# A change to a kernel

A Trainium2 kernel in raw Bass. Each change is traced through the code before it is run; then its result is given, and at the end why.

## The inputs

From the reference program:

~~~python
D_MODEL = 1024
BATCH = 1
SEQ = 256
DEPTH = 1
GRID_W = 64
CTX_LEN = 256
HEAD_DIM = 64
ROPE_THETA = 10000.0
NORM_EPS = 1e-6
Q_BLOCK = 128
DIFF_HEADS = 4
DIFF_V_DIM = 2 * HEAD_DIM
DIFF_WIDTH = DIFF_HEADS * DIFF_V_DIM
GQA_Q_HEADS = 8
GQA_KV_HEADS = 2
GQA_GROUP = GQA_Q_HEADS // GQA_KV_HEADS
GQA_WIDTH = GQA_Q_HEADS * HEAD_DIM
MIX_WIDTH = DIFF_WIDTH + GQA_WIDTH
GQA_KV_WIDTH = GQA_KV_HEADS * HEAD_DIM
IN_COLS = 3 * DIFF_WIDTH + GQA_WIDTH + 2 * GQA_KV_WIDTH
_IN_SPLITS = (DIFF_WIDTH, 2 * DIFF_WIDTH, 3 * DIFF_WIDTH,
              3 * DIFF_WIDTH + GQA_WIDTH, 3 * DIFF_WIDTH + GQA_WIDTH + GQA_KV_WIDTH)
PEER_HEADS = 8
PEER_N_KEYS = 128
PEER_N_EXPERTS = PEER_N_KEYS * PEER_N_KEYS
PEER_QUERY_DIM = 256
PEER_HALF = PEER_QUERY_DIM // 2
PEER_TOPK = 16
PEER_CHUNK = 128
DEPTH_2 = 2
MIX_WIDTH_2 = D_MODEL
FOURIER_WIDTH = MIX_WIDTH_2 // 2
N_HEADS = (MIX_WIDTH_2 - FOURIER_WIDTH) // HEAD_DIM
N_KV_HEADS = 2
KV_GROUP = N_HEADS // N_KV_HEADS
BLOCK = 128
def setup_inputs(seed=0):
    out = dict(first_inputs(seed))
    for name, value in second_inputs(seed + 1).items():
        if name != "x":
            out[name + "_2"] = value
    return out
def setup_inputs(seed=0):
    import zlib
    import numpy as np
    out = dict(_drawn_inputs(seed))
    spreads = {}
    factors = {'norm1_g': 8.0,
     'norm2_g': 8.0,
     'diff_lq1': 8.0,
     'diff_lq2': 3.224,
     'diff_subln_g': 7.713,
     'gqa_q_norm_g': 8.0,
     'gqa_k_norm_g': 8.0,
     'peer_wq': 3.511,
     'peer_subkeys': 3.488,
     'peer_u': 3.946,
     'peer_v': 3.521,
     'norm1_2': 3.694,
     'b_fourier_2': 3.774,
     'q_norm_2': 8.0,
     'k_norm_2': 8.0,
     'sink_2': 8.0,
     'g_fourier_out_2': 6.167,
     'g_attn_out_2': 5.327,
     'norm2_2': 5.524,
     'conv_b_2': 5.462}
    for name, (base, spread) in spreads.items():
        noise = np.random.default_rng([zlib.crc32(name.encode()), seed]).standard_normal(out[name].shape)
        drawn = base * np.exp(spread * noise) if base else spread * noise
        out[name] = __import__('jax').numpy.asarray(drawn.astype(out[name].dtype))
    for name, factor in factors.items():
        out[name] = (out[name] * factor).astype(out[name].dtype)
    return out
~~~

## The kernel

This version passes the check below. Parts that the changes do not touch are left out, as marked.

~~~python
from contextlib import ExitStack
import numpy as np
import concourse.bass as bass
from concourse import mybir
F32 = mybir.dt.float32
F32R = mybir.dt.float32r
U32 = mybir.dt.uint32
ALU = mybir.AluOpType
ACT = mybir.ActivationFunctionType
AX = mybir.AxisListType
P = 128
D = 1024
S = 256
NC = S // P
KD = D // P
# ... lines 16 to 61 left out
def slot_end(j):
    return max(p for p, (i, q) in enumerate(PIECE_AT) if i <= j) + 1
# ... lines 64 to 118 left out
def program(nc, x, ctx, const, lpar, b1w, wq, sk, uv, lw, out):
    with ExitStack() as stack:
# ... lines 121 to 125 left out
        with nc.sbuf_tensor("arena", [P, 82 * 256], F32) as arena, nc.sbuf_tensor("hT", [P, KD, S], F32) as hT, \
# ... lines 127 to 190 left out
        orow = area(40, NC, 1024)
        oT = area(48, KD, P)
        head_sq = [area(52, 4, P), area(60, 4, P)]
        g1b = fg2[:, :]
# ... lines 195 to 284 left out
        sq_done, var_ready, root_done = sem("sq_done"), sem("var_ready"), sem("root_done")
# ... lines 286 to 295 left out
        pt_done, pt_act, pv_done, pv_out = (sem(n) for n in ("pt_done", "pt_act", "pv_done", "pv_out"))
        gd_ready, gb_done, gb_out = sem("gd_ready"), sem("gb_done"), sem("gb_out")
        o_tile, o_out, wo_used, wo_out = sem("o_tile"), sem("o_out"), sem("wo_used"), sem("wo_out")
        g1_in, n2_done, n2_act, n2_dve = sem("g1_in"), sem("n2_done"), sem("n2_act"), sem("n2_dve")
        first_q, first_q_out, first_s, first_ids = sem("first_q"), sem("first_q_out"), sem("first_s"), sem("first_ids")
        row_done, row_out = sem("row_done"), sem("row_out")
# ... lines 302 to 337 left out
        def transposes(pe, g0, tiles, off=0, base=0):
            for i, blocks in enumerate(tiles):
                g = g0 + i
                tile_free(pe, g, off)
                for j, b in enumerate(blocks):
                    last = nc.tensor.transpose(ps[:, base + g % TB, j * P:(j + 1) * P], b, ident)
                last.then_inc(tile_done, 1)
        def leave(eng, ops, g0, parity, off=0, base=0):
            for i, parts in enumerate(ops):
# ... lines 347 to 350 left out
                for dst, lo, hi, scale, bias in parts:
                    src = ps[:, base + g % TB, lo:hi]
                    if parity == 0:
                        if bias is not None:
                            last = nc.scalar.activation(dst, src, ACT.Identity, bias=bias, scale=scale)
                        elif scale is not None:
# ... lines 357 to 359 left out
                    elif bias is not None:
                        last = nc.vector.tensor_scalar(dst, src, scale, bias, ALU.mult, ALU.add)
                    elif scale is not None:
# ... lines 363 to 400 left out
        IN_AT = [(b, q) for b, n in enumerate(IN_PIECES) for q in range(n)]
# ... lines 402 to 418 left out
        def ops_qk():
            return ([[(kT[:, k, :], 0, 512, None, None)] for k in range(5)]
                    + [[(qT[:, k, :], i * S, i * S + S, None, None) for i, k in enumerate(pair)] for pair in QPAIRS])
# ... lines 422 to 435 left out
        def buffers_free(act, l, p):
            if p >= 2 + PIECES:
                act.wait_ge(piece_used, l * PL + p - PIECES + 1)
            elif l == 0 and p < 2:
                act.wait_ge(pair_free, NS + TOPK * (STAGES - 1) + 12)
            elif l == 0:
                act.wait_ge(l_half, 2)
            elif p < 2:
# ... lines 444 to 446 left out
        def weight_high(act, l, *pieces):
            for p in pieces:
# ... lines 449 to 451 left out
                elif q == 0 or l == 0 and p == 2:
# ... lines 453 to 498 left out
        def units():
            return [(c, t) for c in range(NC) for t in UNIT_HEADS[c]]
        def act_pt(act, m):
            act.wait_ge(pt_done, m + 1)
            if m >= 2:
                act.wait_ge(pv_done, m - 1)
            for s in range(1 if units()[m][1] < DIFF else 2):
                last = nc.scalar.activation(PT[:, m % 2, s, :], ps[:, 4 + s, :], ACT.Copy)
            last.then_inc(pt_act, 1)
        def act_rows(act, m):
            c, t = units()[m]
            act.wait_ge(pv_done, m + 1)
            src = ps[:, 6, 256 * (m % 2):256 * (m % 2) + P]
            if t < DIFF:
                last = nc.scalar.activation(orow[:, c, t * P:(t + 1) * P], src, ACT.Copy, scale=rz4[:, m % 4, 0:1])
            else:
                for s in range(2):
                    last = nc.scalar.activation(orow[:, c, t * P + s * HD:t * P + (s + 1) * HD],
                                                src[:, s * HD:(s + 1) * HD], ACT.Copy, scale=rz4[:, m % 4, s:s + 1])
            last.then_inc(pv_out, 1)
        def heads_norm1(dve, V, run, variance, newton, rotate, cos1, sin1, rt, piece):
            dve.wait_ge(sq_done, 2)
# ... lines 521 to 542 left out
        def _(sp):
            head = CO["lam"][0]
            sp.dma_start(cst[:, 0:head], const[:, 0:head]).then_inc(const_in, 16)
            def b1_used(n):
# ... lines 547 to 549 left out
                elif n in IN_SLOT:
# ... lines 551 to 553 left out
            def l_used(l, j):
                if j == 3:
                    sp.wait_ge(yt_done, l * 2 + 2)
                elif j == 4:
# ... lines 558 to 564 left out
            for n in range(B1_SLOTS):
# ... lines 566 to 572 left out
                if n == MOD_A + 1:
                    sp.dma_start(cst[:, head:CW], const[:, head:CW]).then_inc(const2_in, 16)
                    sp.dma_start(g1b, const[:, CW:CW + D]).then_inc(g1_in, 16)
# ... lines 576 to 592 left out
                    load_layer(0, j)
            for l in range(LAYERS):
                for j in range(RING, LSLOTS):
                    l_used(l, j - RING)
                    load_layer(l, j)
                for j in range(RING if l + 1 < LAYERS else 0):
                    l_used(l, LSLOTS - RING + j)
                    load_layer(l + 1, j)
            for i in range(4):
                c, part = i % 2, slice((i // 2) * 512, (i // 2 + 1) * 512)
                sp.wait_ge(dn_out, 4 * LAYERS - 3 + i)
                sp.dma_start(out[c * P:(c + 1) * P, part], xr[:, c, part]).then_inc(out_done, 16)
            sp.wait_ge(out_done, 64)
        @block.gpsimd
        def _(pool):
            nc.gpsimd.memset(sil2[:, :, 2:4], 0.0).then_inc(fills, 1)
            nc.gpsimd.memset(zero, 0.0).then_inc(fills, 1)
            nc.gpsimd.memset(ones, 1.0).then_inc(fills, 1)
            def gather(n, c, k, at):
                pool.sem_inc(pool_passed, 1)
                pool.indirect_dma_start(pairs_at[at], None, uv,
                                        bass.IndirectOffsetOnAxis(ap=ids[:, c, k:k + 1], axis=0))\
                    .then_inc(pair_in[at], 16)
            def stage(n, c):
                pool.wait_ge(ids_ready, n + 1)
                pool.sem_inc(pool_passed, 1)
                for k in range(TOPK):
                    pool.wait_ge(pair_free, TOPK * n + k + 1)
                    gather(n, c, k, k)
# ... lines 622 to 628 stand in the diff
                elif at == 4:
                    pool.wait_ge(mod_used, 1)
                elif at == 6:
                    pool.wait_ge(mod_used, MOD_C)
                elif at == 13:
                    pool.wait_ge(q_done, 1)
                gather(0, 0, k, at)
            pool.wait_ge(ids_ready, 2)
            pool.sem_inc(pool_passed, 1)
            for k in range(TOPK):
                pool.wait_ge(pair_free, NS + FIRST_SLOTS.index(k) + 1)
                gather(1, 1, k, k)
            with pool.Fori(1, PH) as i:
                stage(i * 2, 0)
                stage(i * 2 + 1, 1)
        @block.tensor
        def _(pe):
            pe.wait_ge(const_in, 16)
            def mod_rows(i, bank):
                n = i + IN1 + OUT1
                wait_slot(pe, n)
                for k in range(KD):
                    last = nc.tensor.matmul(ps[0:2, bank, :], sil2[:, k, 0:2], slot(n)[:, k, :],
                                            start=(k == 0), stop=(k == KD - 1))
                last.then_inc(mod_used, 1)
            def mod_cols(i, bank):
                pe.wait_ge(modrow_out, i + 1 if i < MOD_A else i + 1 - MOD_B)
                for jj in range(4):
                    last = nc.tensor.matmul(ps[:, bank, 2 * jj:2 * jj + 2], mod_row(i)[:, jj * P:(jj + 1) * P],
# ... lines 658 to 707 left out
            for p, (b, q) in enumerate(IN_AT):
# ... lines 709 to 712 left out
                elif q == 0 and b == 2:
                    pe.wait_ge(proj_act, 2)
                elif q == 0 and b == 3:
                    pe.wait_ge(proj_dve, 2)
                elif q == 0 and b == 4:
# ... lines 718 to 743 left out
            def scores(m):
                c, t = units()[m]
# ... lines 746 to 752 left out
            def turn(m):
                c, t = units()[m]
                pe.wait_ge(probs_ready, m + 1)
                if m >= 1:
                    pe.wait_ge(pt_act, m)
                for s in range(1 if t < DIFF else 2):
                    src = Pd[:, m % 2, :] if t < DIFF else E[:, m % 2, s, :]
                    for kc in range(4):
                        last = nc.tensor.transpose(ps[:, 4 + s, kc * P:(kc + 1) * P], src[:, kc * P:(kc + 1) * P], ident)
                last.then_inc(pt_done, 1)
            def values(m):
                c, t = units()[m]
                pe.wait_ge(pt_act, m + 1)
                if m >= 2:
                    pe.wait_ge(pv_out, m - 1)
                at = 256 * (m % 2)
                if t < DIFF:
                    for kc in range(4):
                        last = nc.tensor.matmul(ps[:, 6, at:at + P], PT[:, m % 2, 0, kc * P:(kc + 1) * P],
                                                vrow[:, kc, t * P:(t + 1) * P], start=(kc == 0), stop=(kc == 3))
                else:
                    for s in range(2):
                        for kc in range(4):
                            last = nc.tensor.matmul(ps[:, 6, at + s * HD:at + (s + 1) * HD],
                                                    PT[:, m % 2, s, kc * P:(kc + 1) * P],
                                                    vrow[:, kc, 512 + s * HD:512 + (s + 1) * HD],
                                                    start=(kc == 0), stop=(kc == 3))
                last.then_inc(pv_done, 1)
            def turned(c, blocks, bank):
                for k in blocks:
                    last = nc.tensor.transpose(ps[:, bank, (k % 4) * P:(k % 4 + 1) * P], orow[:, c, k * P:(k + 1) * P], ident)
                last.then_inc(o_tile, 1)
            def out_sums(n, bank, *steps):
                wait_slot(pe, OUT_AT + n)
                for i in steps:
                    k = OUT_ORDER[i]
                    last = nc.tensor.matmul(ps[:, bank, :], oT[:, k, :], out_weight(n, k), start=(i == 0),
                                            stop=(i == KD - 1), skip_group_check=True)
                if KD - 1 in steps:
                    last.then_inc(wo_used, 1)
            pe.wait_ge(const2_in, 16)
            pe.wait_ge(sil4_ready, 2)
            pe.wait_ge(proj_act, 10)
# ... lines 796 to 802 stand in the diff
                if m >= 1:
                    values(m - 1)
                if m in MODB_UNIT:
                    i = MODB_UNIT.index(m) + 1
                    pe.wait_ge(mod_out, MOD_A + i)
                    mod_total(i, MODB_BANK[i - 1])
                if m == 10:
                    pe.wait_ge(pv_out, 8)
                    pe.wait_ge(mod_out, MOD_A + 5)
                    turned(0, range(4, KD), 7)
                elif m == 11:
                    pe.wait_ge(rows_ready, 2)
                    pe.wait_ge(o_out, 1)
# ... lines 816 to 834 stand in the diff
            def norm2_tiles(c, banks):
                pe.wait_ge(rows_ready, 3 + 2 * c)
                for k in range(KD):
                    last = nc.tensor.transpose(ps[:, banks[k // 4], (k % 4) * P:(k % 4 + 1) * P],
                                               xn2[c][:, k * P:(k + 1) * P], ident)
                    if k % 4 == 3:
                        last.then_inc(n2_done, 1)
            def queries(c, bank):
                for s in range(2):
                    for i in range(KD):
                        k = i // 2 + 4 * (i % 2)
                        if s == 0:
                            pe.wait_ge(n2_dve if i % 2 else n2_act, 4 * c + i // 2 + 1)
                        last = nc.tensor.matmul(ps[:, bank, s * P:(s + 1) * P], wqb[:, k, s * P:(s + 1) * P],
                                                hT[:, k, c * P:(c + 1) * P], start=(i == 0), stop=(i == KD - 1))
                return last
            def key_sums(c):
                for s in range(2):
                    at = (2 * c + s) * NKEY
                    last = nc.tensor.matmul(ps[:, 1, at:at + NKEY], qTs[:, s, c * P:(c + 1) * P], skT[:, s, :],
                                            start=True, stop=True)
                return last
            def back_to_rows(c, banks):
                for half, bank in enumerate(banks):
                    for k in range(4):
                        last = nc.tensor.transpose(ps[:, bank, k * P:(k + 1) * P],
                                                   hT[:, 4 * half + k, c * P:(c + 1) * P], ident)
                    last.then_inc(row_done, 1)
            def cleared(*banks):
                for b in banks:
# ... lines 865 to 878 stand in the diff
            cleared(4, 5)
# ... lines 880 to 885 stand in the diff
            queries(1, 3).then_inc(q_done, 1)
            pe.wait_ge(q_out, 1)
            pe.wait_ge(topk_read, 1)
            key_sums(1).then_inc(s_done, 1)
            back_to_rows(1, (0, 2))
            pe.wait_ge(row_out, 2)
            mod_cols(MOD_A + MOD_B, 7)
            mod_rows(MOD_A + MOD_B + 1, 6)
            def keys(h):
                pe.wait_ge(wq_in, 16 * h + 16)
                for s in range(2):
                    for k in range(KD):
                        last = nc.tensor.matmul(ps[:, 0, s * S:(s + 1) * S], wqb[:, k, s * P:(s + 1) * P], hT[:, k, :],
                                                start=(k == 0), stop=(k == KD - 1))
                last.then_inc(q_done, 1)
                pe.wait_ge(q_out, h + 1)
                pe.wait_ge(topk_read, 2 * h)
                for c in range(NC):
                    for s in range(2):
                        at = (2 * c + s) * NKEY
                        key = skT[:, 2 * h + s, :] if isinstance(h, int) else \
                            skT[:, bass.ds(2 * h + s, 1), :].rearrange("p a n -> p (a n)")
                        last = nc.tensor.matmul(ps[:, 1, at:at + NKEY], qTs[:, s, c * P:(c + 1) * P], key,
                                                start=True, stop=True)
                last.then_inc(s_done, 1)
            def experts(n, c, close=False, at=range(TOPK)):
                for k in range(TOPK):
                    pe.wait_ge(diag_ready, TOPK * n + k + 1)
                    for b in range(2):
# ... lines 915 to 940 left out
            for l in range(LAYERS):
# ... lines 942 to 973 left out
                def rows_by(p0, w, banks, high, rest, g0=None, only=None):
                    kp = PIECE // w
                    for q in only or range(KD // kp):
                        if g0 is not None:
                            pe.wait_ge(lo_out, l * S_TILES + g0 + (q + 1) * kp)
                        products(p0 + q, [
                            (ps[:, banks[c], 0:w], high[:, q * kp + kk, c * P:(c + 1) * P],
# ... lines 981 to 1059 left out
                def turned(m):
                    pe.wait_ge(l_exp, l * 8 + m + 1)
                    if m >= 2:
                        pe.wait_ge(l_pto, l * 8 + m - 1)
                    for g in range(2):
                        for kc in range(NC):
                            at = (2 * g + kc) * P
                            last = nc.tensor.transpose(ps[:, 6 + m % 2, at:at + P], E2[:, m % 2, at:at + P], ident)
                    last.then_inc(l_pt, 1)
# ... lines 1069 to 1090 left out
                for m in range(8):
# ... lines 1092 to 1095 left out
                    elif m == 3:
                        mix_tiles(0)
                    elif m == 4:
# ... lines 1099 to 1109 left out
                    turned(m)
# ... lines 1111 to 1154 left out
        def _(act):
# ... lines 1156 to 1161 left out
            def squares(rows, acc, j0, n=NC, waste=junk):
                for j in range(n):
                    ins = nc.scalar.activation(waste, rows[:, j, :], ACT.Square, accum_out=acc[:, j0 + j:j0 + j + 1])
# ... lines 1165 to 1168 left out
            def mod_row_out(i, bank):
# ... lines 1170 to 1175 left out
                elif i >= 2:
# ... lines 1177 to 1183 left out
            act.sem_inc(sq_done, 1)
# ... lines 1185 to 1205 left out
            def rows_out(b, j):
# ... lines 1207 to 1209 left out
                elif b == 1:
                    nc.scalar.activation(gkraw[:, j, :], src[:, 0:128], ACT.Copy)
                    nc.scalar.activation(vrow[:, j, 512:640], src[:, 128:256], ACT.Copy).then_inc(proj_act, 1)
                elif b == 2:
                    nc.scalar.activation(gqraw[:, j - 2, :], src, ACT.Copy).then_inc(proj_act, 1)
                else:
                    nc.scalar.activation(vrow[:, j, 0:512], src, ACT.Copy).then_inc(proj_act, 1)
            for j in range(2):
                rows_out(0, j)
            in_high(act, 7, 8)
            act.wait_ge(in_used, in_end(1))
            for j in range(4):
                rows_out(1, j)
            in_high(act, 9, 10, 11)
            act.wait_ge(in_used, in_end(2))
            for j in (2, 3):
                rows_out(2, j)
            act.wait_ge(proj_act, 8)
            nc.scalar.activation(sqk, gkraw, ACT.Square)
            nc.scalar.activation(sqq, gqraw, ACT.Square).then_inc(sq_done, 1)
            in_high(act, 12)
            roots(24, 2)
            in_high(act, 13, 14, 15, 16, 17)
            act.wait_ge(lam_sum, 1)
            nc.scalar.activation(lam[:, 0:2], lam[:, 2:4], ACT.Exp).then_inc(lam_exp, 1)
            act.wait_ge(in_used, IP)
            for j in range(4):
                rows_out(4, j)
            leave(act, ops_qk(), T_QK, 0, base=TURN_BANK)
            act.wait_ge(tile_done, T_BASE)
            def heads_in(call, blocks, bank, gain=1.0):
# ... lines 1241 to 1247 stand in the diff
                for s in range(2):
# ... lines 1249 to 1254 stand in the diff
                    act_pt(act, m - 1)
                if m == 8:
                    act.wait_ge(pv_out, 7)
                    nc.scalar.activation(head_sq[0], orow[:, 0, 0:512].rearrange("p (h d) -> p h d", d=P), ACT.Square)\
                        .then_inc(sq_done, 1)
                elif m == 10:
                    roots(4, 3)
                elif m == 11:
# ... lines 1263 to 1276 stand in the diff
                    nc.scalar.activation(hT[:, k, c * P:(c + 1) * P], ps[:, 0, k * P:(k + 1) * P], ACT.Identity,
                                         bias=modc[:, 24 + k, 0:1], scale=sc2[:, k:k + 1]).then_inc(n2_act, 1)
            def rows_in(c, banks):
                for half, bank in enumerate(banks):
                    act.wait_ge(row_done, 2 * c + half + 1)
                    nc.scalar.activation(hrow[:, c, half * 512:(half + 1) * 512], ps[:, bank, :], ACT.Copy)\
                        .then_inc(row_out, 1)
            def queries_in(c, bank, done, out_done):
                act.wait_ge(done, 1)
# ... lines 1286 to 1295 stand in the diff
            norm2_in(1)
            queries_in(1, 3, q_done, q_out)
            rows_in(1, (0, 2))
            mod_row_out(MOD_A + MOD_B + 1, 6)
            def query_out(h):
                act.wait_ge(q_done, h + 1)
                act.wait_ge(s_done, h)
                nc.scalar.activation(qTs[:, :, :], ps[:, 0, :].rearrange("p (s n) -> p s n", s=2), ACT.Copy)\
                    .then_inc(q_out, 1)
            def softmax(n, c):
                act.wait_ge(best_ready, n + 1)
                nc.scalar.activation(prob[:, c, :], best[:, c, :], ACT.Exp, bias=pz[:, c, 0:1],
                                     accum_out=pz[:, c, 1:2]).then_inc(prob_done, 1)
            def experts(n, c, ends=ENDS):
                for g, end in enumerate(ends):
                    start = ends[g - 1] if g else 0
                    act.wait_ge(dots_ready, TOPK * n + end)
                    part = slice(start, end)
                    nc.scalar.activation(gel[:, c, part], dots[:, c, part], ACT.Gelu).then_inc(gelu_done, 1)
                    act.wait_ge(w_ready, GROUPS * n + g + 1)
                    for k in range(start, end):
                        act.wait_ge(pair_free, TOPK * n + k - 3 + NS)
                        nc.scalar.activation(diag[:, k % 4, :], ident, ACT.Copy, scale=wts[:, c, k:k + 1])\
                            .then_inc(diag_ready, 1)
            query_out(1)
            softmax(0, 0)
            softmax(1, 1)
            experts(0, 0)
            with act.Fori(0, PH - 2) as i:
# ... lines 1325 to 1335 left out
            def squares_of(c):
                act.wait_ge(wo_out, 6 + 2 * c)
                chain.run(nc.scalar.activation(sqx[:, c, :], xr[:, c, :], ACT.Square, accum_out=ss[:, c:c + 1]))
                act.sem_inc(sq_done, 1)
# ... lines 1340 to 1342 left out
            for l in range(LAYERS):
# ... lines 1344 to 1348 left out
                else:
# ... lines 1350 to 1352 left out
                    act.sem_inc(sq_done, 1)
# ... lines 1354 to 1358 left out
                for b in range(3):
                    if b == 1:
                        weight_high(act, l, 5, 6, 7)
                    for c in range(NC):
# ... lines 1363 to 1369 left out
                        elif b == 1:
# ... lines 1371 to 1375 left out
                    if b == 1:
                        act.wait_ge(lproj_out, l * 6 + 4)
                        nc.scalar.activation(sqk2, kraw2, ACT.Square)
                        nc.scalar.activation(sqq2, qraw2, ACT.Square).then_inc(sq_done, 1)
# ... lines 1380 to 1382 left out
                def mix_square(c, half):
                    return nc.scalar.activation(junk_l, mixr[:, c, half * 512:(half + 1) * 512], ACT.Square,
# ... lines 1385 to 1430 left out
                mix_square(1, 1).then_inc(sq_done, 1)
# ... lines 1432 to 1436 left out
                act.sem_inc(sq_done, 1)
# ... lines 1438 to 1472 left out
        def _(dve):
# ... lines 1474 to 1518 left out
            dve.wait_ge(sq_done, 1)
# ... lines 1520 to 1526 left out
            def mod_bias(i, bank):
                dve.wait_ge(modcol_done, i + 1)
                if MOD_A <= i < MOD_A + 2:
                    dve.wait_ge(g1_in, 16)
                    half = g1b[:, (i - MOD_A) * 512:(i - MOD_A + 1) * 512]
# ... lines 1532 to 1603 left out
                    dve.wait_ge(exp_done, 2 * (m - 2) + 2)
                run(V.tensor_reduce(nmx[:, m % 2, :], ps[:, 2 * (m % 2):2 * (m % 2) + 2, :], AX.X, ALU.max))
                V.tensor_scalar(nmx[:, m % 2, :], nmx[:, m % 2, :], -(HD ** -0.5), None, ALU.mult).then_inc(mx_ready, 1)
            def attn_probs(m):
                c, t = units()[m]
                dve.wait_ge(exp_done, 2 * m + 2)
                if m >= 4:
                    dve.wait_ge(pv_out, m - 3)
                r = rz4[:, m % 4, :]
                run(V.reciprocal(r, zs[:, m % 2, :]))
                if t < DIFF:
                    run(V.scalar_tensor_tensor(rzl, r[:, 1:2], zs[:, m % 2, 0:1], lam[:, 3:4], ALU.mult, ALU.mult))
                    if m >= 2:
                        dve.wait_ge(pt_done, m - 1)
                    V.scalar_tensor_tensor(Pd[:, m % 2, :], E[:, m % 2, 1, :], rzl, E[:, m % 2, 0, :], ALU.mult, ALU.add)\
                        .then_inc(probs_ready, 1)
                    dve.wait_ge(probs_ready, m + 1)
                else:
                    dve.sem_inc(probs_ready, 1)
            attn_max(0)
            attn_max(1)
            def heads_variance(c):
                dve.wait_ge(sq_done, 3 + c)
                run(V.tensor_reduce(ss[:, 0:4], head_sq[c], AX.X, ALU.add))
                variance(4, P)
            def heads_scale(c):
                newton(4, 3 + 2 * c)
                run(V.tensor_scalar(rstd[:, 0:4], rstd[:, 0:4], 1.0 - LAM0, None, ALU.mult))
                dve.wait_ge(pv_out, 16 if c else 8)
# ... lines 1633 to 1639 stand in the diff
                if m == 11:
                    heads_scale(0)
                elif m == 13:
                    dve.wait_ge(mod_out, MOD_A + MOD_B)
                    run(V.tensor_scalar(sc2, modc[:, 32:40, 0], 1.0, None, ALU.add))
                    run(V.tensor_tensor(sc2, sc2, con("n2g"), ALU.mult))
                attn_probs(m)
                if m + 2 < 16:
                    attn_max(m + 2)
                mod_part(dve, *range(part_at, part_at + MODB_PARTS[m]))
                part_at += MODB_PARTS[m]
                if m == 9:
                    heads_variance(0)
            assert part_at == KD * MOD_B
            def square_of_chunk1():
                run(V.tensor_tensor_reduce(out=junk_v, in0=xr[:, 1, :], in1=xr[:, 1, :], scale=1.0, scalar=0.0,
                                           op0=ALU.mult, op1=ALU.add, accum_out=ss[:, 1:2]))
            def gated(row, banks, call0):
                for i, (c, n, bank) in enumerate(banks):
                    dst = xr[:, c, n * 512:(n + 1) * 512]
                    t = hot
# ... lines 1661 to 1670 stand in the diff
                variance(1, D)
                newton(1, 4 + 2 * c)
                V.tensor_scalar(xn2[c], xr[:, c, :], rstd[:, 0:1], None, ALU.mult).then_inc(rows_ready, 1)
            def norm2_out(c, bank):
                dve.wait_ge(n2_done, 2 * c + 2)
# ... lines 1676 to 1686 stand in the diff
                V.max_index(idx[:, 0:8], vals[:, 0:8], src)
                run(V.max(vals[:, 8:16], repl[:, 0:src.shape[1]]), settle=True)
                run(V.max_index(idx[:, 8:16], vals[:, 8:16], repl[:, 0:src.shape[1]]), settle=True)
            def first_topk():
                dve.wait_ge(first_s, 1)
                dve.sem_inc(passed, 1)
                for s in range(2):
                    top16(sval[:, s, :], sidx[:, s, :], ps[:, 1, s * NKEY:(s + 1) * NKEY])
                dve.sem_inc(topk_read, 1)
                run(V.tensor_tensor(cand.rearrange("p (a b) -> p a b", a=TOPK),
                                    sval[:, 0, :].unsqueeze(2).broadcast_to([P, TOPK, TOPK]),
                                    sval[:, 1, :].unsqueeze(1).broadcast_to([P, TOPK, TOPK]), ALU.add), settle=True)
                run(V.tensor_copy(sif[:, :, :], sidx[:, :, :]))
                for half in range(2):
                    part, src = slice(8 * half, 8 * half + 8), repl if half else cand
                    if half:
                        run(V.match_replace(repl, best[:, 0, 0:8], cand, NEG), settle=True)
                    run(V.max(best[:, 0, part], src), settle=True)
                    run(V.max_index(pos[:, 0, part], best[:, 0, part], src), settle=True)
                    run(V.tensor_scalar(pos[:, 1, part], pos[:, 0, part], 15, None, ALU.bitwise_and))
                    run(V.tensor_scalar(pos[:, 0, part], pos[:, 0, part], 4, None, ALU.logical_shift_right))
                    run(V.tensor_copy(posf[:, :, part], pos[:, :, part]))
                    h4 = hot[:, 0:256].rearrange("p (s k a) -> p s k a", s=2, a=TOPK)
                    run(V.tensor_tensor(h4, posf[:, :, part].unsqueeze(3).broadcast_to([P, 2, 8, TOPK]),
                                        con("iota").unsqueeze(1).unsqueeze(1).broadcast_to([P, 2, 8, TOPK]), ALU.is_equal))
                    run(V.tensor_tensor(h4, h4, sif[:, :, :].unsqueeze(2).broadcast_to([P, 2, 8, TOPK]), ALU.mult))
                    run(V.tensor_reduce(pick[:, :, part], h4, AX.X, ALU.add))
                    V.scalar_tensor_tensor(ids[:, 0, part], pick[:, 0, part], float(NKEY), pick[:, 1, part],
                                           ALU.mult, ALU.add).then_inc(ids_ready if half else first_ids, 1)
# ... lines 1716 to 1728 left out
                run(V.tensor_scalar(pos[:, 0, :], pos[:, 0, :], 4, None, ALU.logical_shift_right))
                run(V.tensor_copy(posf[:, :, :], pos[:, :, :]))
                run(V.tensor_copy(sif[:, :, :], sidx[:, :, :]))
                h3 = hot.rearrange("p (k a) -> p k a", a=TOPK)
                h4 = hot.rearrange("p (s k a) -> p s k a", s=2, a=TOPK)
                run(V.tensor_tensor(h3, posf[:, :, :].rearrange("p s k -> p (s k)").unsqueeze(2).broadcast_to([P, 32, TOPK]),
                                    con("iota").unsqueeze(1).broadcast_to([P, 32, TOPK]), ALU.is_equal))
                run(V.tensor_tensor(h4, h4, sif[:, :, :].unsqueeze(2).broadcast_to([P, 2, TOPK, TOPK]), ALU.mult))
                run(V.tensor_reduce(pick[:, :, :].rearrange("p s k -> p (s k)"), h3, AX.X, ALU.add))
                V.scalar_tensor_tensor(ids[:, c, :], pick[:, 0, :], float(NKEY), pick[:, 1, :], ALU.mult, ALU.add)\
                    .then_inc(ids_ready, 1)
            def weights(n, c, g, ends):
                part = slice(ends[g - 1] if g else 0, ends[g])
                dve.wait_ge(gelu_done, GROUPS * n + g + 1)
                V.scalar_tensor_tensor(wts[:, c, part], prob[:, c, part], pz[:, c, 2:3], gel[:, c, part],
                                       ALU.mult, ALU.mult).then_inc(w_ready, 1)
            def dot(n, c, k, at):
                dve.wait_ge(pair_in[at], 16 * n + 16)
                V.tensor_tensor_reduce(out=urows[at], in0=urows[at], in1=hrow[:, c, :], scale=1.0, scalar=0.0,
                                       op0=ALU.mult, op1=ALU.add, accum_out=dots[:, c, k:k + 1]).then_inc(dots_ready, 1)
            def products(n, c, ends=ENDS):
                for g, end in enumerate(ends):
                    start = ends[g - 1] if g else 0
                    for k in range(start, end):
                        dot(n, c, k, k)
                        if k == start and g > 0:
                            weights(n, c, g - 1, ends)
                    if g == 0:
                        dve.wait_ge(prob_done, n + 1)
# ... lines 1758 to 1764 stand in the diff
            for k in range(2):
                dot(0, 0, k, FIRST_SLOTS[k])
            topk(1, 0, 1)
            mod_bias(MOD_A + MOD_B, 7)
            for k in range(2, TOPK):
                dot(0, 0, k, FIRST_SLOTS[k])
                if k == 3:
                    dve.wait_ge(prob_done, 1)
                    run(V.reciprocal(pz[:, 0, 2:3], pz[:, 0, 1:2]))
                if k % 4 == 0:
                    weights(0, 0, k // 4 - 1, ENDS)
            weights(0, 0, 3, ENDS)
            mod_bias(MOD_A + MOD_B + 1, 3)
            dve.wait_ge(row_out, 4)
            with dve.Fori(0, PH - 1) as i:
                chain.enter(i, 2 * (4 * 3 + 1 + 7 + 1))
                topk(i * 2 + 2, i + 1, 0)
                products(i * 2 + 1, 1)
                topk(i * 2 + 3, i + 1, 1)
                products(i * 2 + 2, 0)
                chain.leave(PH - 1)
            dve.wait_ge(mod_out, MODS)
            for k in range(8):
                last = V.tensor_scalar(diag2[:, k, :], ident, modc[:, 40 + k, 0:1], None, ALU.mult)
            last.then_inc(gd_ready, 1)
            dve.wait_ge(lpar_in, 16)
            V.tensor_tensor(lpv(0, "n1"), lpv(0, "n1"), con("fgc"), ALU.mult).then_inc(l_par, 1)
            V.tensor_tensor(fg2[:, :], con("fg"), con("fg"), ALU.mult).then_inc(fg2_ready, 1)
            products(STAGES - 1, 1, LAST_ENDS)
# ... lines 1794 to 1797 left out
            gated(g2b, [(0, n, 4 + n) for n in range(2)], 4)
            dve.wait_ge(pair_free, NS + TOPK * STAGES)
            for n in range(2):
                gated(g2b, [(1, n, 6 + n)], 6 + n)
# ... lines 1802 to 1805 left out
            for l in range(LAYERS):
                off = l * (L_TILES // 2)
                def statistics(call, *between):
                    square_of_chunk1()
                    dve.wait_ge(sq_done, call + 1)
# ... lines 1811 to 1820 left out
                if l == 0:
                    dve.wait_ge(fg2_ready, 1)
                    for c in range(NC):
                        dve.wait_ge(sq_done, 5 + c)
# ... lines 1825 to 1866 left out
                dve.wait_ge(sq_done, l * 4 + 7)
# ... lines 1868 to 1940 left out
                dve.wait_ge(sq_done, l * 4 + 8)
# ... lines 1942 to 2021 left out
def kernel(**inp):
# ... lines 2023 to 2067 left out
    early = {IN_SLOT[i]: ktiles(parts[n]) for i, n in enumerate(("dk", "kv", "gq", "dq", "dv"))}
# ... lines 2069 to 2108 left out
~~~

## The check

Each version is built for the chip and then run in the instruction-level simulator with its race detector on. The run must end, and the outputs must be finite and agree with the reference within bounds. A version can fail by a data race, a semaphore race, a deadlock, NaN or inf, wrong values, a read of memory that it has not written, or a refusal by the build. The simulator fills memory that was never written with NaN and refuses most reads of bytes that still belong to an earlier tile.

## Change 1, to the kernel above

~~~diff
--- before.py
+++ after.py
@@ -622,7 +622,9 @@
             pool.wait_ge(first_ids, 1)
             pool.sem_inc(pool_passed, 1)
             for k, at in enumerate(FIRST_SLOTS):
-                if k == 8:
+                if k == 0:
+                    pool.wait_ge(pv_done, 16)
+                elif k == 8:
                     pool.wait_ge(ids_ready, 1)
                 if at == 0:
                     pool.wait_ge(wo_used, 4)
@@ -796,7 +798,7 @@
             scores(0)
             pe.wait_ge(proj_act, 12)
             scores(1)
-            for m in range(16):
+            for m in range(14):
                 if m + 2 < 16:
                     scores(m + 2)
                 turn(m)
@@ -816,19 +818,14 @@
                     turned(0, range(4), 7)
                 elif m == 12:
                     pe.wait_ge(o_out, 2)
-                    out_sums(0, 7, 0, 1)
+                    out_sums(0, 7, 0, 1, 2, 3)
                 elif m == 13:
-                    out_sums(0, 7, 2, 3)
+                    out_sums(0, 7, 4, 5, 6, 7)
                     pe.wait_ge(mod_out, MOD_A + MOD_B)
-                    out_sums(1, 5, 0, 1)
-                elif m == 14:
-                    out_sums(1, 5, 2, 3)
-                    out_sums(0, 7, 4, 5)
-                elif m == 15:
-                    out_sums(0, 7, 6, 7)
-                    out_sums(1, 5, 4, 5, 6, 7)
-            values(15)
-            turned(1, range(4, KD), 4)
+                    out_sums(1, 5, *range(KD))
+            values(13)
+            pe.wait_ge(wo_out, 1)
+            turned(1, range(4, KD), 7)
             pe.wait_ge(exp_done, 32)
             pe.wait_ge(o_out, 3)
             out_sums(0, 2, 0, 1, 2, 3)
@@ -865,14 +862,19 @@
                     nc.tensor.matmul(ps[:, b, :], zero, cst[:, 0:512], start=True, stop=False, skip_group_check=True)
             norm2_tiles(0, (0, 1))
             pe.wait_ge(wq_in, 16)
-            pe.wait_ge(pv_out, 16)
-            queries(0, 6).then_inc(first_q, 1)
+            pe.wait_ge(wo_out, 2)
+            queries(0, 5).then_inc(first_q, 1)
             pe.wait_ge(sk_in, 16)
             pe.wait_ge(first_q_out, 1)
             key_sums(0).then_inc(first_s, 1)
-            pe.wait_ge(wo_out, 2)
+            turn(14)
+            out_sums(1, 3, 0, 1)
+            values(14)
+            turn(15)
+            out_sums(1, 3, 2, 3)
+            values(15)
             back_to_rows(0, (0, 7))
-            out_sums(1, 3, 0, 1, 2, 3)
+            pe.wait_ge(pt_act, 16)
             pe.wait_ge(rows_ready, 4)
             pe.wait_ge(row_out, 1)
             turned(1, range(4), 0)
@@ -880,6 +882,7 @@
             pe.wait_ge(o_out, 4)
             out_sums(0, 2, 4, 5, 6, 7)
             out_sums(1, 3, 4, 5, 6, 7)
+            pe.wait_ge(pv_out, 16)
             mod_rows(MOD_A + MOD_B, 6)
             norm2_tiles(1, (0, 2))
             pe.wait_ge(wo_out, 4)
@@ -1241,7 +1244,7 @@
                 act.wait_ge(o_tile, call)
                 nc.scalar.activation(oT[:, blocks[0]:blocks[-1] + 1, :], ps[:, bank, :].rearrange("p (k n) -> p k n", n=P),
                                      ACT.Copy, scale=gain).then_inc(o_out, 1)
-            for m, (c, t) in enumerate(units()):
+            def exponentials(m):
                 act.wait_ge(mx_ready, m + 1)
                 if m >= 2:
                     act.wait_ge(pt_done, m - 1)
@@ -1249,6 +1252,8 @@
                     nc.scalar.activation(E[:, m % 2, s, :], ps[:, 2 * (m % 2) + s, :], ACT.Exp,
                                          bias=nmx[:, m % 2, s:s + 1], scale=HD ** -0.5,
                                          accum_out=zs[:, m % 2, s:s + 1]).then_inc(exp_done, 1)
+            for m in range(15):
+                exponentials(m)
                 if m >= 2:
                     act_rows(act, m - 2)
                 if m >= 1:
@@ -1263,14 +1268,10 @@
                     heads_in(1, range(4, KD), 7)
                 elif m == 12:
                     heads_in(2, range(4), 7, con("subg"))
+            exponentials(15)
+            act_rows(act, 13)
             table(ACT.Sqrt)
-            act_rows(act, 14)
-            act_pt(act, 15)
-            act_rows(act, 15)
-            act.wait_ge(pv_out, 16)
-            nc.scalar.activation(head_sq[1], orow[:, 1, 0:512].rearrange("p (h d) -> p h d", d=P), ACT.Square)\
-                .then_inc(sq_done, 1)
-            heads_in(3, range(4, KD), 4)
+            heads_in(3, range(4, KD), 7)
             def norm2_in(c):
                 act.wait_ge(n2_done, 2 * c + 1)
                 for k in range(4):
@@ -1286,10 +1287,17 @@
                 nc.scalar.activation(qTs[:, :, c * P:(c + 1) * P],
                                      ps[:, bank, 0:S].rearrange("p (s n) -> p s n", s=2), ACT.Copy).then_inc(out_done, 1)
             roots(1, 4)
+            norm2_in(0)
+            queries_in(0, 5, first_q, first_q_out)
+            act_pt(act, 14)
+            act_rows(act, 14)
+            act_pt(act, 15)
+            act_rows(act, 15)
+            rows_in(0, (0, 7))
+            act.wait_ge(pv_out, 16)
+            nc.scalar.activation(head_sq[1], orow[:, 1, 0:512].rearrange("p (h d) -> p h d", d=P), ACT.Square)\
+                .then_inc(sq_done, 1)
             roots(4, 5)
-            norm2_in(0)
-            queries_in(0, 6, first_q, first_q_out)
-            rows_in(0, (0, 7))
             heads_in(4, range(4), 0, con("subg"))
             mod_row_out(MOD_A + MOD_B, 6)
             roots(1, 6)
@@ -1633,7 +1641,7 @@
                 o3 = orow[:, c, 0:512].rearrange("p (h d) -> p h d", d=P)
                 V.tensor_tensor(o3, o3, rstd[:, 0:4].unsqueeze(2).broadcast_to([P, 4, P]), ALU.mult).then_inc(rows_ready, 1)
             part_at = MODB_EARLY
-            for m in range(16):
+            for m in range(14):
                 if m - 1 in MODB_UNIT:
                     i = MODB_UNIT.index(m - 1)
                     mod_bias(MOD_A + i + 1, MODB_BANK[i])
@@ -1661,10 +1669,9 @@
                     run(V.tensor_tensor(t, ps[:, bank, :], row[:, n * 512:(n + 1) * 512], ALU.mult))
                     V.tensor_tensor(dst, dst, t, ALU.add).then_inc(wo_out, 1)
                     dve.wait_ge(wo_out, call0 + i + 1)
-            def residual(c, banks):
-                for n in range(2):
-                    dve.wait_ge(wo_used, 2 * c + n + 1)
-                    gated(g1b, [(c, n, banks[n])], 2 * c + n)
+            def residual(c, n, bank):
+                dve.wait_ge(wo_used, 2 * c + n + 1)
+                gated(g1b, [(c, n, bank)], 2 * c + n)
             def norm2_rows(c):
                 run(V.tensor_tensor_reduce(out=xn2[c], in0=xr[:, c, :], in1=xr[:, c, :], scale=1.0, scalar=0.0,
                                            op0=ALU.mult, op1=ALU.add, accum_out=ss[:, 0:1]))
@@ -1676,11 +1683,12 @@
                 for k in range(4, KD):
                     V.tensor_scalar(hT[:, k, c * P:(c + 1) * P], ps[:, bank, (k - 4) * P:(k - 3) * P], sc2[:, k:k + 1],
                                     modc[:, 24 + k, 0:1], ALU.mult, ALU.add).then_inc(n2_dve, 1)
-            residual(0, (7, 5))
+            residual(0, 0, 7)
+            attn_probs(14)
+            residual(0, 1, 5)
             norm2_rows(0)
-            heads_variance(1)
+            attn_probs(15)
             norm2_out(0, 1)
-            heads_scale(1)
             def top16(vals, idx, src):
                 run(V.max(vals[:, 0:8], src), settle=True)
                 run(V.match_replace(repl[:, 0:src.shape[1]], vals[:, 0:8], src, NEG), settle=True)
@@ -1758,7 +1766,10 @@
                         run(V.reciprocal(pz[:, c, 2:3], pz[:, c, 1:2]))
                 weights(n, c, len(ends) - 1, ends)
             first_topk()
-            residual(1, (2, 3))
+            heads_variance(1)
+            heads_scale(1)
+            residual(1, 0, 2)
+            residual(1, 1, 3)
             norm2_rows(1)
             norm2_out(1, 2)
             dve.wait_ge(row_out, 2)
~~~

### Trace

**Step 1. Hunks in order.**
- Pool: the first gather also waits `pv_done` 16.
- PE loop: 14 trips. `out_sums` for chunk 0 (banks 7, 5) are compressed into m = 12 and 13. `values(13)` follows, then `wait_ge(wo_out, 1)` and `turned(1, range(4, KD), 7)`, formerly bank 4.
- PE middle: `queries(0, 5)` replaces bank 6 and waits `wo_out` 2. `turn`/`values` 14 and 15 come after `key_sums(0)`. `out_sums(1, 3, ...)` is split among them, and `pt_act` 16 is added.
- PE: `pv_out` 16 is added before `mod_rows(..., 6)`.
- ACT: the loop becomes 15 trips plus `exponentials(15)`. Units 14 and 15 leave after `queries_in(0, 5)`. The chunk-1 square moves after `rows_in(0)`.
- DVE: 14 trips. `attn_probs(14)` and `(15)` sit among the residuals. `heads_variance(1)` and `heads_scale(1)` follow `first_topk()`, and `residual` takes one bank.

**Step 2. Do the shortened loops lose modulation work?** DVE trips 14 and 15 also held `mod_bias` and `mod_part`. At m == 13 the same queue already does `dve.wait_ge(mod_out, MOD_A + MOD_B)` before that trip's parts. All of that stage's parts must therefore precede it, because nothing later on DVE could satisfy the wait. The trailing entries of `MODB_PARTS` must be zero, and `assert part_at == KD * MOD_B` stays met. PE keeps trips through 13 and waited for the same count there before.

**Step 3. Scores and exponentials at the end.** PE trip 13 still issues `scores(15)`. DVE trip 13 still issues `attn_max(15)`, which waits `exp_done` 28. ACT trip 14 does `exponentials(14)` (`pt_done` 13), `act_rows(12)` (`pv_done` 13) and `act_pt(13)` (`pt_done` 14, `pv_done` 12). Then `exponentials(15)` waits `pt_done` 14, given by `turn(13)` on trip 13, and `act_rows(13)` waits `pv_done` 14 from the post-loop `values(13)`. That needs `pt_act` 14 and `pv_out` 12, both already issued by ACT. No cycle.

**Step 4. Bank 7 and bank 5.** `turned(0, ...)` in bank 7 is left by `heads_in`, and trip 12 waits `o_out` 2 before `out_sums(0, 7, 0, 1, 2, 3)`. Trip 13 finishes steps 4..7 with `start` only at step 0, giving `wo_used` 1. `out_sums(1, 5, *range(KD))` gives 2. Could `turn(14)` want bank 5? It uses bank 5 only for t >= DIFF. The earlier version kept open sums in bank 5 across `turn(14)` and `turn(15)`, with bank 5 first started after `turn(13)`, whose `pt_act` wait covers units up to 12 only. Units 13, 14 and 15 are thus differential heads, using bank 4 alone.

DVE reads bank 7 in `residual(0, 0, 7)` and gives `wo_out` 1. PE waits it before `turned(1, range(4, KD), 7)`.

**Step 5. Is `orow[:, 1, 512:1024]` complete by then?** `values(13)` waits `pv_out` 12, so units 0..11 are in. The old place had `pv_out` 14. Unit 13 is differential by step 4. Only unit 12 could be a GQA unit still unordered. `UNIT_HEADS` is left out. There are eight units per chunk, four of each kind. If the four GQA units of chunk 1 are 8..11, the wait is exact. With 13..15 differential, only one differential unit lies in 8..12, and the printed lines do not say which. This place stays conditional.

**Step 6. oT.** `heads_in(3, range(4, KD), 7)` overwrites `oT` blocks 4..7. Its `o_tile` 3 comes from a transpose issued after every chunk-0 `out_sums`. The Trainium skill (TensorE) states that matmuls start and complete in program order, so the old reads are finished. `o_out` 3 gates `out_sums(0, 2, ...)`, and `exp_done` 32 frees banks 0..3.

**Step 7. The middle chain as a possible deadlock.** DVE: `residual(0,0,7)`, `attn_probs(14)` (`exp_done` 30, `pv_out` 11, `pt_done` 13), `residual(0,1,5)`, `norm2_rows(0)` making `rows_ready` 3, `attn_probs(15)` (`exp_done` 32, `pv_out` 12, `pt_done` 14), `norm2_out(0, 1)`.
ACT: `heads_in(3)`, `roots(1, 4)`, `norm2_in(0)`, `queries_in(0, 5, ...)`, then `act_pt(14)`.
PE: `norm2_tiles(0)` on `rows_ready` 3, `queries(0, 5)` on `wo_out` 2, `key_sums(0)`, `turn(14)` (`probs_ready` 15, `pt_act` 14), `values(14)` (`pt_act` 15, `pv_out` 13), `turn(15)` (`probs_ready` 16, `pt_act` 15), `values(15)` (`pt_act` 16, `pv_out` 14).
ACT supplies `pt_act` 15, `pv_out` 15, `pt_act` 16 and `pv_out` 16 in turn. Every wait has an earlier supplier. The SP lines that load `wq_in` and `sk_in` are left out.

**Step 8. Counted calls.** `rows_ready`: 2 after `heads_scale(0)`, 3 `norm2_rows(0)`, 4 `heads_scale(1)`, 5 `norm2_rows(1)`. PE waits 3, 4 and 5 in that order. Newton calls 3, 4, 5, 6 face `roots` 3, 4, 5, 6 on ACT. `sq_done` 4 still follows the chunk-1 square. `first_topk` needs nothing from that square, so DVE reaches `heads_variance(1)`.

**Step 9. Banks after the queries.** Bank 5: `wo_out` 2 before, `first_q_out` 1 after. Bank 1: `n2_dve` waits precede `key_sums(0)`. Bank 0 is free for `back_to_rows` since all `n2_act` waits were met. Bank 7 is free by `o_out` 3. `turned(1, range(4), 0)` waits `row_out` 1. `cleared(4, 5)` cannot hit bank 4 while `act_pt(15)` reads it: `values(15)` has already waited `pt_act` 16, and the added `pe.wait_ge(pt_act, 16)` only repeats that. Bank 6 is guarded by `pv_out` 16 before `mod_rows`.

**Step 10. Memory now living longer: gathers.** Pd, PT and vrow outlive `first_s`. First gathers could overwrite them; `pool.wait_ge(pv_done, 16)` at k == 0 puts them after PE's last read. Later slots follow on the same queue. `orow` was already needed until the chunk-1 output sums, so its slot must be ordered behind `wo_used` 4 or later.

**Step 11. Does `head_sq[1]` (`area(60, 4, P)`) meet an early gather?** Its write and read now follow the start of `first_topk`, whose first half releases gathers through `first_ids`. Formerly its DVE read came before. 512 floats occupy units 60 and 61. If that slot stood before slot 0 in `FIRST_SLOTS`, nothing would order the accesses. Behind slot 0, `wo_used` 4 needs `o_out` 4, `rows_ready` 4 and hence the variance read. `pairs_at` and `FIRST_SLOTS` are left out. The neighbouring placement, `oT` at 48 and `head_sq[0]` at 52, fits a late scratch region, but this is not proved.

**Step 12. Norm scratch against attention.** `xn2[0]`, the qTs half and top-k scratch are now written before units 14 and 15 are finished. `hT` is its own tensor and `hot` was already used by `gated`. The remaining addresses are left out. `hrow` is still written after `values(15)`, because `row_done` follows it.

**Step 13. Weighing.** No printed line yields a certain cycle, wrong count or bank conflict. The riskiest new access is the late `head_sq[1]`, closed by `wo_used` 4 if its gather slot is late. Next is `orow` unit 12, closed by `pv_out` 12 if that unit is differential. Should either fail, a data race would be the first report. The added guards (`pv_done` 16, `pt_act` 16, `wo_out` 1 and 2, `pv_out` 16) match each lifetime that can be traced. The forecast is a pass, with a race as the residual risk.

Verdict before the run: it passes the check (chance of passing: 68 in 100).

### Result

The version passed the check. It also gave the right result on a Trainium2 chip.

## Why change 1 passed

A near version failed with a data race:

~~~text
RaceCondition: Single-core race (core 0)
READ(arena) without proper synchronization with prior op WRITE(arena) which is Activation instruction #168, but this READ is only synchronized with Activation instructions through #167.
Prior Instruction I-6532 : ACT Activation wait:S[row_done]>=1 out=[dt.float32@arena_set+16384:[[20992, 128], [1, 512]]] in=[dt.float32@ps_set:[[4096, 128], [1, 512]], 0, 1, 0] func=ActivationFunctionType.Copy  update:S[row_out]++1
[cut]
~~~

From that version to this one:

~~~diff
--- before.py
+++ after.py
@@ -869,9 +869,10 @@
             key_sums(0).then_inc(first_s, 1)
             turn(14)
-            back_to_rows(0, (0, 7))
+            out_sums(1, 3, 0, 1)
             values(14)
             turn(15)
-            out_sums(1, 3, 0, 1, 2, 3)
+            out_sums(1, 3, 2, 3)
             values(15)
+            back_to_rows(0, (0, 7))
             pe.wait_ge(pt_act, 16)
             pe.wait_ge(rows_ready, 4)
@@ -1290,8 +1291,8 @@
             queries_in(0, 5, first_q, first_q_out)
             act_pt(act, 14)
-            rows_in(0, (0, 7))
             act_rows(act, 14)
             act_pt(act, 15)
             act_rows(act, 15)
+            rows_in(0, (0, 7))
             act.wait_ge(pv_out, 16)
             nc.scalar.activation(head_sq[1], orow[:, 1, 0:512].rearrange("p (h d) -> p h d", d=P), ACT.Square)\
~~~

The fragile point is the first write of `hrow`. `rows_in(0, (0, 7))` copies into arena bytes that a pending attention unit still needs. In this version PE issues `back_to_rows(0, (0, 7))` after `values(15)`. The Trainium skill (TensorE) says matmuls start and complete in program order, so `row_done` means that every attention read on PE is finished. `act.wait_ge(row_done, 2 * c + half + 1)` then holds the copy back.

The near version put `back_to_rows` between `turn(14)` and `values(14)`, and `rows_in` directly after `act_pt(act, 14)`. Its message shows an ACT Copy of 512 floats waiting `row_done` 1 and updating `row_out`: the first `hrow` copy, instruction #168. The read was ordered only through #167, which fits `act_pt(14)`, the copy just before. That is what `pt_act` 15 gives PE, and `values(14)` and `turn(15)` both wait for 15. The reader is therefore likely one of those two, reading `vrow` or `Pd`; the message does not name it, and the arena map is left out.

The deciding rule comes from the message: a read must be synchronized with the prior write to the same bytes. The kernel before change 1 was protected the same way, with `back_to_rows(0, (0, 7))` after `values(15)`.

The trace in hindsight. The forecast was right. Step 12 decided it: "`hrow` is still written after `values(15)`, because `row_done` follows it." It got one sentence, while the final step named `head_sq[1]` the riskiest access.

Step 5 is false where it says "This place stays conditional". On ACT `act_rows(12)` is issued before `act_pt(13)`, and `values(13)` waits `pt_act` 14. The message counts an ACT wait as covering all instructions through that number, so unit 12 is covered whatever its kind.

Steps 10 and 11 rested on the left-out `FIRST_SLOTS` and `pairs_at`; the run reported no race there. Step 11 goes too far where it says "nothing would order the accesses": the pool also waits `q_done` 1 at slot 13, and `queries(1, 3)` gives that only after `norm2_tiles(1, (0, 2))` has waited `rows_ready` 5, which DVE raises after `heads_variance(1)`. Step 2 inferred the unseen `MODB_PARTS`; the assert held at build.

To carry over. When attention units are moved past a stage that reuses their arena bytes, check that the semaphore releasing the overwrite is raised after the last `values` and `turn`, not just after the wait that frees its PSUM bank.
